# A change to a kernel

A Trainium2 kernel in raw Bass. Each change is traced through the code before it is run; then its result is given, and at the end why.

## The inputs

From the reference program:

~~~python
D_MODEL = 1024
BATCH = 1
SEQ = 256
DEPTH = 2
HEAD_DIM = 64
HG_HEADS = 4
HG_WIDTH = HG_HEADS * HEAD_DIM
HG_CHUNK = 64
ATT_HEADS = 8
ATT_KV_HEADS = 2
ATT_WIDTH = ATT_HEADS * HEAD_DIM
ATT_KV_WIDTH = ATT_KV_HEADS * HEAD_DIM
WINDOW = 128
ROPE_THETA = 10000.0
SG_GROUPS = 4
SG_WIDTH = SG_GROUPS * HEAD_DIM
SG_CHUNK = 128
MIX_WIDTH = HG_WIDTH + ATT_WIDTH + SG_WIDTH
IN_SPLITS = (HG_WIDTH, HG_WIDTH, HG_WIDTH, HG_WIDTH,
             ATT_WIDTH, ATT_KV_WIDTH, ATT_KV_WIDTH,
             SG_WIDTH, SG_WIDTH)
IN_WIDTH = sum(IN_SPLITS)
D_FF = 2816
PLE_DIM = 256
N_NORMS = 8
EPS = 1e-6
MASK_VALUE = -1e30
LB_FLOOR = 1e-30
N_META = 16
N_A_LAYERS = DEPTH // 2
N_B_LAYERS = DEPTH - N_A_LAYERS
CONV_W = 3
N_HEADS = 8
QK_NOPE_DIM = 128
QK_ROPE_DIM = 64
V_DIM = 128
Q_RANK = 384
KV_RANK = 256
Q_BLOCK = 128
N_GROUPS = 8
EXPERTS_PER_GROUP = 8
N_EXPERTS = N_GROUPS * EXPERTS_PER_GROUP
TOP_K_IN_GROUP = 2
D_EXPERT = 256
EXPERT_BLOCK = 128
NORM_EPS = 1e-6
def setup_inputs(seed=0):
    out = dict(first_inputs(seed))
    for name, value in second_inputs(seed + 1).items():
        if name != "x":
            out[name + "_2"] = value
    return out
def setup_inputs(seed=0):
    import zlib
    import numpy as np
    out = dict(_drawn_inputs(seed))
    spreads = {}
    factors = {'attn_sinks': 4.041,
     'norm_mix_g_2': 3.59,
     'norm_ffn_g_2': 3.805,
     'kv_norm_g_2': 8.0,
     'ckv_norm_g_2': 8.0,
     'cq_norm_g_2': 8.0,
     'final_norm_g_2': 2.827}
    for name, (base, spread) in spreads.items():
        noise = np.random.default_rng([zlib.crc32(name.encode()), seed]).standard_normal(out[name].shape)
        drawn = base * np.exp(spread * noise) if base else spread * noise
        out[name] = __import__('jax').numpy.asarray(drawn.astype(out[name].dtype))
    for name, factor in factors.items():
        out[name] = (out[name] * factor).astype(out[name].dtype)
    return out
~~~

## The kernel

This version passes the check below. Parts that the changes do not touch are left out, as marked.

~~~python
from contextlib import ExitStack
import numpy as np
import concourse.bass as bass
from concourse import mybir
F32 = mybir.dt.float32
I32 = mybir.dt.int32
ALU = mybir.AluOpType
ACT = mybir.ActivationFunctionType
AX = mybir.AxisListType
P = 128
D = 1024
KD = D // P
SEQ = 256
DEPTH = 2
META = 16
T2 = META + SEQ
EPS = 1e-6
SLOTS = 4
UNIT = 6144
# ... lines 20 to 23 left out
HD = 64
LN_FLOOR = float(np.log(np.float32(1e-30)))
NG = 8
NE = 64
# ... lines 28 to 33 left out
Q_RANK = 384
KV_RANK = 256
ROPE2 = 64
NH2 = 8
# ... lines 38 to 43 left out
def const_table():
    p = np.arange(P)[:, None].astype(np.float64)
    c = np.arange(P)[None, :].astype(np.float64)
    parts, at, n = [], {}, 0
# ... lines 48 to 50 left out
        at[name] = (n, a.shape[1])
# ... lines 52 to 88 left out
def expert_parts(gate, up, down):
# ... lines 90 to 92 left out
    dn = down.reshape(layers, experts, 2, P, D).transpose(0, 1, 3, 2, 4).reshape(layers, experts, 1, P, PART)
    return np.ascontiguousarray(np.concatenate([gu, dn], 2))
def w_out_rows(w):
    heads = w[:, 256:768].reshape(DEPTH, 2, 4, HD, D).transpose(0, 2, 1, 3, 4).reshape(DEPTH, 512, D)
# ... lines 97 to 111 stand in the diff
    ang = (np.arange(T2, dtype=np.float32)[None, :] * inv[np.arange(P) % 32][:, None]).astype(np.float32).astype(np.float64)
    sign = np.where(np.arange(P) % ROPE2 < 32, -1.0, 1.0)[:, None]
    return np.concatenate([np.cos(ang), np.sin(ang) * sign], 1).astype(np.float32)
def row_starts(shapes):
    at, n = {}, 0
    for name in ROWS2:
        at[name] = n
# ... lines 119 to 156 left out
        self.attT_ready = sem("attT_ready")
# ... lines 158 to 160 left out
        self.roped = sem("roped")
# ... lines 162 to 187 left out
        self.conv_ready = sem("conv_ready")
        self.h2_half = sem("h2_half")
# ... lines 190 to 194 left out
        self.out_done = sem("out_done")
        self.strips_done = sem("strips_done")
        self.strips_copied = sem("strips_copied")
        self.const2_loaded = sem("const2_loaded")
        self.final_loaded = sem("final_loaded")
        self.mla_down_done = sem("mla_down_done")
# ... lines 201 to 203 left out
        self.mla_copied = sem("mla_copied")
        self.mla_products = sem("mla_products")
        self.mla_roped = sem("mla_roped")
        self.mla_scores = sem("mla_scores")
# ... lines 208 to 234 left out
def build(nc, A, out):
    ctx = ExitStack()
    with ctx:
        def sb(name, shape, dt=F32):
            return ctx.enter_context(nc.sbuf_tensor(name, shape, dt))
        S = Semaphores(lambda name: ctx.enter_context(nc.semaphore(name)))
        S_mla = [ctx.enter_context(nc.semaphore(f"mla_loaded{i}")) for i in range(5)]
        unit_loaded = [ctx.enter_context(nc.semaphore(f"unit_loaded{i}")) for i in range(SLOTS)]
        unit_free = [ctx.enter_context(nc.semaphore(f"unit_free{i}")) for i in range(SLOTS)]
        ring = sb("ring", [P, SLOTS, UNIT])
        h = sb("h", [P, 3, D])
        xn = sb("xn", [P, 3, D])
        xT = sb("xT", [P, KD, T2])
# ... lines 248 to 252 left out
        arena = sb("arena", [P, ARENA])
        PS = ctx.enter_context(nc.psum_tensor("PS", [P, 8, 512], F32))
# ... lines 255 to 257 left out
        def cst(name):
            o, n = CONST_AT[name]
            return const2[:, o:o + n] if name in SECOND else const[:, o:o + n]
# ... lines 261 to 289 left out
        def take(at, shape):
            n = int(np.prod(shape))
            assert at + n <= ARENA, (at, shape)
            v = arena[:, at:at + n]
            if len(shape) == 2:
                v = v.rearrange("p (a b) -> p a b", a=shape[0])
            elif len(shape) == 3:
                v = v.rearrange("p (a b c) -> p a b c", a=shape[0], b=shape[1])
            elif len(shape) == 4:
                v = v.rearrange("p (a b c d) -> p a b c d", a=shape[0], b=shape[1], c=shape[2])
            return v
# ... lines 301 to 329 left out
        def xcol(t):
            return slice(META + P * t, META + P * (t + 1)) if t < 2 else slice(0, META)
# ... lines 332 to 382 left out
        def tile2(v):
            return v.rearrange("p (a b) -> p a b", a=2)
        def slot_w(slot, k, w):
            return ring[:, slot, 0:k * w].rearrange("p (k w) -> p k w", k=k)
# ... lines 387 to 395 left out
        def several(name, n):
            return [[ctx.enter_context(nc.semaphore(f"moe{i}_{name}{j}")) for j in range(n)] for i in range(DEPTH)]
        slot_free = several("slot_free", SLOTS)
# ... lines 399 to 404 left out
        convT = take(2180, [KD, T2])
        rb3, rb3sq = arena[:, 4400:4400 + T2], arena[:, 4672:4672 + T2]
        diag3 = take(4944, [3, P])
        strips = take(5328, [2, 512])
        conv_out_a = take(6352, [10, 512])
        conv_out_b = rowsf[:, 1024:4096].rearrange("p (k n) -> p k n", k=6)
        def conv_out(n, k):
            if n == 0:
                return conv_out_a[:, k, :]
            return conv_out_a[:, 8 + k, :] if k < 2 else conv_out_b[:, k - 2, :]
        wr = take(11704, [KD, NG + NE])
# ... lines 416 to 444 left out
        rope_rows_ = take(0, [2, T2])
        rsb, ksb, qsb = [arena[:, 544 + T2 * i:544 + T2 * (i + 1)] for i in range(3)]
        latsq = take(1360, [5, T2])
        ropetmp = take(2720, [2, 2, T2])
        ckvT = take(3808, [2, T2])
        cqT = take(4352, [3, T2])
        krT = arena[:, 5296:5296 + T2]
        qrT = take(5568, [NH2 // 2, T2])
# ... lines 453 to 467 stand in the diff
            return v.rearrange("p (h k) -> p h k", k=META)
        def mla_weights(sp, groups):
            def load(n, dst, src, pieces):
                w = src.shape[1] // pieces
                for i in range(pieces):
# ... lines 473 to 484 stand in the diff
                    sp.dma_start(slot_w(n, KD, 512)[:, a:a + 4], wo[:, a:a + 4, 512 * n:512 * (n + 1)]).then_inc(S_mla[4], 16)
        MLA_LOADS = [2, 2, 2, 3, 4]
        def mla_spread(pe, n):
# ... lines 488 to 500 left out
        def mla_pe(pe):
            mm = nc.tensor.matmul
            for t in range(2):
# ... lines 504 to 520 stand in the diff
                    mla_spread(pe, 1)
            pe.wait_ge(S_mla[1], 16 * MLA_LOADS[1])
            down(dq, xT, 0, 4)
# ... lines 524 to 528 left out
            item = 0
            def bank_of():
                nonlocal item
                if item >= 4:
                    pe.wait_ge(S.mla_copied, item - 3)
                item += 1
                return (item - 1) % 4
            pe.wait_ge(S.mla_latents, 2)
            pe.wait_ge(S_mla[2], 16 * MLA_LOADS[2])
# ... lines 538 to 545 left out
            for t in range(3):
                w = META if t == 2 else P
                for hf in range(2):
                    b = bank_of()
                    for k in range(2):
                        last = mm(PS[0:w, b, :], lhsT=ckvT[:, k, xcol(t)], rhs=ukv[:, k, 4 * hf:4 * hf + 4, P:2 * P],
                                  start=k == 0, stop=k == 1)
# ... lines 553 to 591 stand in the diff
                pe.wait_ge(S.xn_ready, PROBS0 + s + 1)
                if p is None:
                    for hd in range(NH2):
                        c = slice(hd * META, (hd + 1) * META)
                        last = nc.tensor.transpose(PS[0:META, b, c], prob_meta[:, c], ident[0:META, 0:META])
                else:
                    for i in range(2):
                        for c in keys(t)[1]:
                            ck = META if c == 2 else P
                            last = nc.tensor.transpose(PS[0:ck, b + i, c * P:(c + 1) * P], prob[s % 4][:, i, xcol(c)], ident)
                last.then_inc(S.mla_probs_turned, 1)
            def outputs(s):
# ... lines 604 to 609 left out
                else:
                    pieces = keys(t)[1]
                    for i in range(2):
                        hd = 2 * p + i
                        for n_, c in enumerate(pieces):
                            ck = META if c == 2 else P
# ... lines 616 to 642 stand in the diff
            for u, (t, n) in enumerate(((0, 0), (0, 1), (1, 0), (1, 1))):
                act.wait_ge(S.h2T_vec, H2T_VEC[2] + u + 1)
                h2_copied(2, u + 1, t, n, 4 + u, cols("norm_mix_g_2", 8, 8))
            for u, (t, n) in enumerate(((0, 0), (0, 1), (1, 0), (1, 1))):
                h2_square(2, u + 1, t, n)
# ... lines 648 to 663 stand in the diff
                for hf in range(2):
# ... lines 665 to 672 stand in the diff
                if p is None:
                    a_.activation(prob_meta, prob_meta, ACT.Exp).then_inc(S.mla_probs, 1)
                    return
                nk = keys(t)[0]
                for i in range(2):
                    last = a_.activation(prob[s % 4][:, i, 0:nk], prob[s % 4][:, i, 0:nk], ACT.Exp,
                                         bias=sneg[:, b + i:b + i + 1], accum_out=ssum[:, b + i:b + i + 1])
                last.then_inc(S.mla_probs, 1)
            def probs_copied(s):
                (t, p), b = STEPS[s], bank_set(s)
                act.wait_ge(S.mla_probs_turned, s + 1)
                if p is None:
                    a_.activation(probT_meta, PS[0:META, b, 0:NH2 * META], ACT.Copy).then_inc(S.mla_probsT, 1)
                    return
                nx = len(keys(t)[1]) - 1
                a_.activation(probT[s % 4][:, :, 0:nx, :], PS[:, b:b + 2, 0:nx * P].rearrange("p i (c q) -> p i c q", q=P), ACT.Copy)
                a_.activation(probT[s % 4][0:META, :, 2, :], PS[0:META, b:b + 2, 2 * P:3 * P], ACT.Copy).then_inc(S.mla_probsT, 1)
            def outputs_copied(s):
                (t, p), b = STEPS[s], bank_set(s)
                act.wait_ge(S.mla_pv, s + 1)
                if p is None:
                    a_.activation(xT[:, :, 0:META], meta_heads(PS[:, b + 1, 0:NH2 * META]), ACT.Copy).then_inc(S.attT_ready, 1)
# ... lines 695 to 706 stand in the diff
            v_, settle = nc.vector, dve.drain
            kv_gain = cols("kv_norm_g_2", 8)
            for u, (t, n) in enumerate(((0, 0), (0, 1), (1, 0), (1, 1))):
# ... lines 710 to 722 left out
            def latent_rstd(n, width, r):
# ... lines 724 to 726 left out
                dve.drain().then_inc(S.ms_ready, 1)
                dve.wait_ge(S.rstd_ready, r + 1)
            v_.tensor_scalar(eps_ms, ms[:, 0:3], EPS, None, ALU.mult)
# ... lines 730 to 738 stand in the diff
            v_.tensor_tensor(krT, krT, rsb, ALU.mult)
            latent_rstd(2, KV_RANK, 31)
            diagonal()
# ... lines 742 to 747 left out
            diagonal()
            spread(5, qsb)
            settle()
# ... lines 751 to 761 stand in the diff
            def masked(s):
                (t, p), b, c = STEPS[s], bank_set(s), 2 * (s % 4)
                dve.wait_ge(S.mla_scores, s + 1)
# ... lines 765 to 776 left out
                nk = keys(t)[0]
# ... lines 778 to 784 left out
            def scaled(s):
# ... lines 786 to 795 left out
                    return
                nk = keys(t)[0]
                pv = prob[s % 4][:, :, 0:nk]
# ... lines 799 to 810 stand in the diff
                v = ring[:, i, :].rearrange("p (s k f) -> p s k f", s=3, k=KD)
                load(16, i, [(v[:, s], bcu[:, :, s * D + 256 * i:s * D + 256 * (i + 1)]) for s in range(3)])
            w = A["conv_w_out_2"][0].rearrange("(k p) f -> p k f", p=P)
            sp.wait_ge(S.h_upd, 9)
            for a, b in ((0, 3), (3, 6), (6, 8)):
                sp.dma_start(conv_out_a[:, a:b], w[:, a:b, 0:512]).then_inc(S.final_loaded, 16)
            sp.dma_start(conv_out_a[:, 8:10], w[:, 0:2, 512:1024]).then_inc(S.final_loaded, 16)
            for a, b in ((2, 5), (5, 8)):
                sp.dma_start(conv_out_b[:, a - 2:b - 2], w[:, a:b, 512:1024]).then_inc(S.final_loaded, 16)
# ... lines 820 to 822 left out
        def experts(sp, i):
            def part(e, j, n):
                src = A["expert_parts"][i][e]
                return sp.dma_start(ring[:, j, PART * n:PART * (n + 1)], src[:, n].rearrange("o p w -> p (o w)"))
            def gate_up(e, j, half):
                part(e, j, half).then_inc(gu_loaded[i][half], 16)
            def down(e, j):
                part(e, j, 2).then_inc(M[i].dn_loaded, 16)
            for pair in ((0, 1), (2, 3)) if i == 0 else ((2, 3), (0, 1)):
                for j in pair:
                    sp.wait_ge(slot_free[i][j], 1)
# ... lines 834 to 838 left out
            sp.wait_ge(M[i].routed, 1)
# ... lines 840 to 855 left out
        H2_HALF = {1: 0, 2: 5, 3: 10, 4: 15}
# ... lines 857 to 859 left out
        def h2_copied(b, turned_at, t, n, bank, gain):
            act = nc.scalar
            act.wait_ge(S.h2_turned, H2_TURNED[b] + turned_at)
            for k in range(4):
                last = act.activation(xT[:, 4 * n + k, xcol(t)], PS[:, bank, k * P:(k + 1) * P], ACT.Copy,
                                      scale=gain[:, 4 * n + k:4 * n + k + 1])
            last.then_inc(S.h2T_act, 1)
        def h2_square(b, half_at, t, n):
            act = nc.scalar
            if half_at is not None:
                act.wait_ge(S.h2_half, H2_HALF[b] + half_at)
            pr, c = (META, slice(0, D)) if t == 2 else (P, slice(512 * n, 512 * n + 512))
            return act.activation(xn[0:pr, t, c], h[0:pr, t, c], ACT.Square, scale=1.0 / 32, accum_out=ssq[0:pr, n, t:t + 1])
        def meta_copied(dve, b, turned_at, bank, outs):
            dve.wait_ge(S.h2_turned, H2_TURNED[b] + turned_at)
            for dst, gain in outs:
                last = nc.vector.tensor_tensor(dst[:, :, 0:META], PS[:, bank, 0:KD * META].rearrange("p (k w) -> p k w", w=META),
                                               gain.unsqueeze(2).to_broadcast([P, KD, META]), ALU.mult)
            last.then_inc(S.h2T_vec, 1)
        def last_quarter(dve, b, turned_at, gain):
            dve.wait_ge(S.h2_turned, H2_TURNED[b] + turned_at)
            nc.vector.tensor_tensor(xT[:, 4:8, xcol(1)], PS[:, 3, :].rearrange("p (k w) -> p k w", w=P),
                                    gain[:, 4:8].unsqueeze(2).to_broadcast([P, 4, P]), ALU.mult).then_inc(S.h2T_vec, 1)
# ... lines 883 to 886 left out
        def h2_turn(b, t, n, bank, half_at):
            pe = nc.tensor
            if b:
                pe.wait_ge(S.h2_half, H2_HALF[b] + half_at)
            if t == 2:
                for k in range(KD):
                    last = pe.transpose(PS[:, bank, k * META:(k + 1) * META], h[0:META, 2, k * P:(k + 1) * P], ident[0:META, 0:META])
            else:
# ... lines 895 to 942 stand in the diff
            pe.wait_ge(S.h2T_vec, H2T_VEC[b] + 1)
            logits(2)
            pe.wait_ge(S.h2T_act, H2T_ACT[b] + 3)
# ... lines 946 to 949 left out
        def out_act(act, i, gain):
            b = 2 * i + 1
            act.wait_ge(S.strips_done, 4 * i + 4)
            nc.scalar.activation(strips, PS[:, 4:6, :], ACT.Copy).then_inc(S.strips_copied, 1)
# ... lines 954 to 977 stand in the diff
            act.dma_start(const2, A["const_table2"]).then_inc(S.const2_loaded, 16)
            router_loads(act, 0)
            gain = cols("norm_mix_g_2", 8)
# ... lines 981 to 990 left out
            for t in range(2):
                act.wait_ge(S.h2_half, H2_HALF[4] + t + 1)
                a_.activation(xn[:, t, :], h[:, t, :], ACT.Square, scale=1.0 / 32, accum_out=ssq[:, 0, t:t + 1]).then_inc(S.h2_sq, 1)
        def router_loads(act, i):
            with nc.allow_non_contiguous_dma(reason="short rows"):
                act.dma_start(wr[:, :, 0:NG], A["w_grp_2"][i].rearrange("(k p) f -> p k f", p=P)).then_inc(M[i].router_loaded, 16)
                act.dma_start(gk, A["norm_ffn_g_2"][i].rearrange("(p k) -> p k", k=KD)).then_inc(M[i].router_loaded, 16)
            act.dma_start(wr[:, :, NG:], A["w_exp_2"][i].rearrange("(k p) f -> p k f", p=P)).then_inc(M[i].router_loaded, 16)
        def moe_act(act, i, r):
# ... lines 1000 to 1002 left out
            act.drain()
# ... lines 1004 to 1026 left out
        def second_vec(dve, rstd):
            v_, settle = nc.vector, dve.drain
            v_.memset(zp[:, :, 0:2], 0.0)
            gain = cols("norm_mix_g_2", 8)
# ... lines 1031 to 1067 left out
        def moe_vec(dve, i, r):
# ... lines 1069 to 1107 left out
            tmp = e1.rearrange("p t (e g) -> p t e g", e=8)
# ... lines 1109 to 1244 left out
            for t, banks in ((0, 6), (1, 0), (2, 2))[0:3 - i]:
# ... lines 1246 to 1250 left out
                else:
                    w = META if t == 2 else P
                    v_.tensor_tensor(tile2(h[0:w, t, :]), tile2(h[0:w, t, :]), PS[0:w, banks:banks + 2, :],
                                     ALU.add).then_inc(S.h2_half, 1)
        def second_pe(pe, loaded, dense):
# ... lines 1256 to 1262 left out
            for x in range(KD):
                slot, j, b = x // 2, x % 2, x % 2
# ... lines 1265 to 1267 left out
                if x >= 2:
                    pe.wait_ge(S.conv_ready, x - 1)
# ... lines 1270 to 1277 left out
                            spread_ = mm(PS[:, 7, xcol(t)], lhsT=cst("ones")[0:r, :], rhs=diag3[0:r, t, 0:r], start=True, stop=True)
                        spread_.then_inc(S.r_done, 1)
                last.then_inc(S.conv_products, 1)
                if j == 1:
# ... lines 1282 to 1291 stand in the diff
            for k in range(kk):
                last = nc.tensor.matmul(PS[0:rows_, bank, at:at + width], lhsT=src[:, k, xcol(t)], rhs=w[:, k, 0:width],
                                        start=k == 0, stop=k == kk - 1)
            return last
        def moe_pe(pe, i):
# ... lines 1297 to 1320 left out
            mm(PS[:, 7, 0:32], lhsT=cst("ones")[0:NE, :], rhs=cmpe[0:NE, :], start=True, stop=True).then_inc(M[i].pe_step, 1)
# ... lines 1322 to 1381 left out
        def _(sp):
# ... lines 1383 to 1385 left out
            def load(use, slot, parts):
                assert len(parts) == 3
                sp.wait_ge(unit_free[slot], use + 1)
                for dst, src in parts:
                    sp.dma_start(dst, src).then_inc(unit_loaded[slot], 16)
# ... lines 1391 to 1393 left out
            def kparts(slot, w, c0, n, splits=(0, 3, 6, 8)):
                dst = slot_w(slot, KD, n)
                src = w.rearrange("o (k p) f -> p (o k) f", p=P)
# ... lines 1397 to 1404 left out
            def ffn(l, u0, gu, down):
                gu, down = A[gu][bass.ds(l, 1)], A[down][bass.ds(l, 1)]
# ... lines 1407 to 1483 left out
        def _(act):
# ... lines 1485 to 1517 left out
            def mixer(l):
# ... lines 1519 to 1533 left out
                def exps(i):
                    act.wait_ge(S.scores_ready, 3 * l + i + 1)
                    h0, st = (0, (sneg, ssink, ssum, sden)) if i < 2 else (4, None)
                    if i:
                        st = (stats1[1], stats1[2], stats1[3], stats1[4])
                    neg, sink, total, den = st
                    n = 8 if i == 0 else 4
                    for hd in range(n):
                        c = slice(h0 + hd, h0 + hd + 1)
                        a_.activation(probs[i][:, hd, :], probs[i][:, hd, :], ACT.Exp, bias=neg[:, c], accum_out=total[:, c])
                    a_.activation(den[:, h0:h0 + n], sink[:, h0:h0 + n], ACT.Exp).then_inc(S.probs_ready, 1)
                def probs_copied(i):
                    act.wait_ge(S.probs_turned, 3 * l + i + 1)
                    b = (0, 5, 0)[i]
                    a_.activation(pT_[i].rearrange("p j q -> p (j q)") if i == 0 else pT_[i].rearrange("p j c q -> p (j c q)"),
                                  PS[:, b:b + 2, :].rearrange("p a b -> p (a b)"), ACT.Copy).then_inc(S.probsT_ready, 1)
# ... lines 1550 to 1633 left out
            for name in ROWS2:
# ... lines 1635 to 1637 left out
                src = ap.rearrange(f"{dims} (k c) -> ({dims} k) c", c=P) if dims else ap.rearrange("(k c) -> k c", c=P)
# ... lines 1639 to 1659 left out
        def _(dve):
# ... lines 1661 to 1669 left out
            def post(l, i, n0, factor, src, made=None):
# ... lines 1671 to 1673 left out
                def half(v, u):
# ... lines 1675 to 1736 left out
            def mixer(l):
# ... lines 1738 to 1829 left out
                def scaled(i):
                    n, h0, w = ((8, 0, P), (4, 0, 2 * P), (4, 4, 2 * P))[i]
                    total, den, inv = (ssum, sden, srden) if i == 0 else stats1[3:6]
                    hs = slice(h0, h0 + n)
                    dve.wait_ge(S.probs_ready, 3 * l + i + 1)
                    v_.tensor_tensor(inv[:, hs], total[:, hs], den[:, hs], ALU.add)
                    settle()
                    v_.reciprocal(inv[:, hs], inv[:, hs])
                    settle()
                    v_.tensor_tensor(probs[i], probs[i], inv[:, hs].unsqueeze(2).to_broadcast([P, n, w]),
                                     ALU.mult).then_inc(S.probs_scaled, 1)
# ... lines 1841 to 1905 left out
            def ple(l):
                dve.wait_ge(S.proj_done, l + 1)
                def half(u):
# ... lines 1909 to 1948 left out
        def _(pe):
# ... lines 1950 to 1968 left out
            def ffn(l, m, u0, n, with_p=False):
                def gate_up(f, local):
                    unit = u0 + local // 2
                    slot = unit % SLOTS
# ... lines 1973 to 1983 left out
                def down_part(local, t, n, first=False, final=False):
                    slot, j = (u0 + local // 2) % SLOTS, local % 2
# ... lines 1986 to 1989 left out
                def down(f, local, first=False):
# ... lines 1991 to 2027 left out
            def mixer(l):
# ... lines 2029 to 2089 left out
                def scores(i):
# ... lines 2091 to 2094 left out
                    nk = P if i == 0 else 2 * P
                    qs = slice(0, P) if i == 0 else slice(P, 2 * P)
                    for n in range(8 if i == 0 else 4):
                        g, j = (n % 2, n // 2) if i == 0 else (i - 1, n)
                        r = slice(64 * g, 64 * g + 64)
                        at = 4 * g + j if i == 0 else j
# ... lines 2101 to 2103 left out
                def probs_turn(i):
                    pe.wait_ge(S.probs_scaled, 3 * l + i + 1)
                    b = (0, 5, 0)[i]
                    p = probs[i].rearrange("p h k -> p (h k)")
                    for n in range(8):
                        last = nc.tensor.transpose(PS[:, b + n // 4, (n % 4) * P:(n % 4 + 1) * P], p[:, n * P:(n + 1) * P], ident)
                    last.then_inc(S.probs_turned, 1)
# ... lines 2111 to 2279 left out
~~~

## The check

Each version is built for the chip and then run in the instruction-level simulator with its race detector on. The run must end, and the outputs must be finite and agree with the reference within bounds. A version can fail by a data race, a semaphore race, a deadlock, NaN or inf, wrong values, a read of memory that it has not written, or a refusal by the build. The simulator fills memory that was never written with NaN and refuses most reads of bytes that still belong to an earlier tile. The race detector takes semaphore waits and drains, with what follows from them, as order. Queue order serves between TensorE's matmuls and transposes, except in the row-tile case below; on another engine it does not order a compute instruction's write after an earlier compute instruction's read, whatever the distance. It also counts as data races, when nothing orders them, two engines on one PSUM bank and 32-partition quadrant, reads included; two matmuls from different row tiles of one tiling mode into one bank and quadrant; and two Pool instructions in which different Q7 cores both read or both write the same 16 partitions, the cores being counted from each operand's start partition. A wait on an engine's compute instruction covers its earlier compute instructions. Most reads of SBUF or PSUM bytes last written under another tensor's name are refused, padding included.

## Change 1, to the kernel above

~~~diff
--- before.py
+++ after.py
@@ -97,15 +97,11 @@
     return np.ascontiguousarray(np.concatenate([w[:, 0:256], heads, w[:, 768:1024]], 1))
 def by_partition(w, k):
     return np.ascontiguousarray(w.reshape(k, P, -1).transpose(1, 0, 2).reshape(P, -1))
-def swapped(w):
-    half = w.shape[-1] // 2
-    return np.concatenate([w[..., half:], w[..., :half]], -1)
 def mla_parts(dkv, dq, ukv, uq):
     rope = dkv[:, KV_RANK:]
-    down = np.concatenate([dkv[:, :KV_RANK], rope, rope, swapped(rope), swapped(rope)], 1)
+    down = np.concatenate([dkv[:, :KV_RANK], rope, rope], 1)
     heads = uq.reshape(Q_RANK, NH2, P + ROPE2)
-    ropes = heads[:, :, P:]
-    up = np.concatenate([x.reshape(Q_RANK, -1) for x in (heads[:, :, :P], ropes, swapped(ropes))], 1)
+    up = np.concatenate([x.reshape(Q_RANK, -1) for x in (heads[:, :, :P], heads[:, :, P:])], 1)
     return by_partition(down, KD), by_partition(dq, KD), by_partition(ukv, 2), by_partition(up, 3)
 def rope_rows():
     inv = np.float32(10000.0) ** (-np.arange(0, ROPE2, 2, dtype=np.float32) / np.float32(ROPE2))
@@ -453,15 +449,16 @@
         val = take(6656, [3, NH2 * P])
         diagm = take(9728, [3, P])
         knT, qnT = xT2, xT
-        prob = [take(544 * i, [2, T2]) for i in range(4)]
-        probT = [take(2176 + 768 * i, [2, 3, P]) for i in range(4)]
+        prob = [take(10112 + 544 * i, [2, T2]) for i in range(4)]
+        probT = [take(at, [2, 3, P]) for at in (544, 1312, 2720, 3488)]
         eps_ms = small[:, 192:195]
         mtop, msum = stats1[0], stats1[1]
-        STEPS = [(2, None)] + [(t, p) for t in range(2) for p in range(4)]
+        STEPS = [(t, p) for t in range(2) for p in range(4)]
+        STEPS.insert(7, (2, None))
         NS = len(STEPS)
         PROBS0, OUT0, PAIR0 = 2 * DEPTH, 2 * DEPTH, 3 * DEPTH
         def bank_set(s):
-            return 2 * ((s + 3) % 4)
+            return 2 * (s % 2 if s < 4 else (s - 2) % 3)
         def keys(t):
             return {0: (META + P, [0, 2]), 1: (T2, [0, 1, 2])}[t]
         def meta_heads(v):
@@ -473,12 +470,12 @@
                     sp.dma_start(dst[:, w * i:w * (i + 1)], src[:, w * i:w * (i + 1)]).then_inc(S_mla[n], 16)
             for half in range(2):
                 sp.wait_ge(gu_used[0][half], groups * GROUP)
-            load(0, ring[:, 0, 0:4096], A["mla_dkv"], 2)
+            load(0, ring[:, 0, 0:3072], A["mla_dkv"], 2)
             load(1, ring[:, 1, 0:3072], A["mla_dq"], 2)
             load(2, ring[:, 2, 0:4096], A["mla_ukv"], 2)
             sp.wait_ge(M[0].dn_used, groups * 2 * GROUP)
-            load(3, ring[:, 3, :], A["mla_uq"], 3)
-            sp.wait_ge(S.mla_down_done, 7)
+            load(3, ring[:, 3, 0:4608], A["mla_uq"], 3)
+            sp.wait_ge(S.mla_down_done, 6)
             wo = A["w_o_2"][0].rearrange("(k p) f -> p k f", p=P)
             for n in range(2):
                 for a in (0, 4):
@@ -504,17 +501,17 @@
                 for n in range(2):
                     h2_turn(2, t, n, 4 + 2 * t + n, 2 * t + n + 1)
             h2_turn(2, 2, 0, 3, 5)
-            dkv = ring[:, 0, 0:4096].rearrange("p (k f) -> p k f", k=KD)
+            dkv = ring[:, 0, 0:3072].rearrange("p (k f) -> p k f", k=KD)
             dq = ring[:, 1, 0:3072].rearrange("p (k f) -> p k f", k=KD)
             ukv = ring[:, 2, 0:4096].rearrange("p (k h f) -> p k h f", k=2, h=NH2)
-            uq = ring[:, 3, :].rearrange("p (k f) -> p k f", k=3)
+            uq = ring[:, 3, 0:4608].rearrange("p (k f) -> p k f", k=3)
             def down(w, src, m, bank):
                 for k in range(KD):
                     last = mm(PS[:, bank, 0:T2], lhsT=w[:, k, m * P:(m + 1) * P], rhs=src[:, k, :], start=k == 0, stop=k == KD - 1)
                 last.then_inc(S.mla_down_done, 1)
             pe.wait_ge(S_mla[0], 16 * MLA_LOADS[0])
             pe.wait_ge(S.h2T_vec, H2T_VEC[2] + 5)
-            for m in range(4):
+            for m in range(3):
                 down(dkv, xT2, m, m)
                 if m == 1:
                     pe.wait_ge(S.h2T_act, H2T_ACT[2] + 4)
@@ -553,39 +550,48 @@
                     last.then_inc(S.mla_products, 1)
             pe.wait_ge(S.mla_latents, 3)
             pe.wait_ge(S_mla[3], 16 * MLA_LOADS[3])
-            for pair in range(NH2 // 2):
+            pe.drain().then_inc(slot_free[1][2], 1)
+            def q_rope(pair):
                 if pair >= 2:
                     pe.wait_ge(S.mla_roped, pair - 1)
-                for turn in range(2):
-                    c0 = D + 512 * turn + pair * P
-                    for k in range(3):
-                        last = mm(PS[:, 4 + 2 * (pair % 2) + turn, 0:T2], lhsT=uq[:, k, c0:c0 + P], rhs=cqT[:, k, :],
-                                  start=k == 0, stop=k == 2)
+                for k in range(3):
+                    last = mm(PS[:, 6 + pair % 2, 0:T2], lhsT=uq[:, k, D + pair * P:D + (pair + 1) * P], rhs=cqT[:, k, :],
+                              start=k == 0, stop=k == 2)
                 last.then_inc(S.qk_turned, 1)
-            for hd in range(NH2):
-                b = bank_of()
+            def q_head(hd):
+                if hd >= 2:
+                    pe.wait_ge(S.mla_copied, KV_ITEMS + hd - 1)
                 for k in range(3):
-                    last = mm(PS[:, b, 0:T2], lhsT=uq[:, k, hd * P:(hd + 1) * P], rhs=cqT[:, k, :], start=k == 0, stop=k == 2)
+                    last = mm(PS[:, 4 + hd % 2, 0:T2], lhsT=uq[:, k, hd * P:(hd + 1) * P], rhs=cqT[:, k, :], start=k == 0, stop=k == 2)
                 last.then_inc(S.mla_products, 1)
-            assert item == MLA_ITEMS
-            for slot in (2, 3):
-                pe.drain().then_inc(slot_free[1][slot], 1)
-            pe.wait_ge(S.mla_copied, MLA_ITEMS)
-            pe.wait_ge(S.mla_roped, NH2 // 2)
+            def queries(pair):
+                q_rope(pair)
+                q_head(2 * pair)
+                q_head(2 * pair + 1)
             def scores(s):
                 (t, p), b = STEPS[s], bank_set(s)
-                if s >= 4:
-                    pe.wait_ge(S.attT_ready, OUT0 + s - 3)
-                for i in range(NH2 if p is None else 2):
-                    hd = i if p is None else 2 * p + i
-                    r = slice(64 * (hd % 2), 64 * (hd % 2) + 64)
-                    if p is None:
-                        nk, o = META, PS[0:META, b + hd % 2, hd // 2 * META:(hd // 2 + 1) * META]
-                    else:
-                        nk = keys(t)[0]
-                        o = PS[:, b + i, 0:nk]
-                    mm(o, lhsT=qnT[:, hd, xcol(t)], rhs=knT[:, hd, 0:nk], start=True, stop=False)
-                    last = mm(o, lhsT=qrT[r, hd // 2, xcol(t)], rhs=krT[r, 0:nk], start=False, stop=True)
+                if s < 4:
+                    pe.wait_ge(S.mla_copied, KV_ITEMS + 2 * s + 2)
+                    pe.wait_ge(S.mla_roped, s + 1)
+                if s in (2, 3):
+                    pe.wait_ge(S.attT_ready, OUT0 + s - 1)
+                elif s == 4:
+                    pe.wait_ge(S.mla_copied, MLA_ITEMS)
+                elif s > 4:
+                    pe.wait_ge(S.attT_ready, OUT0 + s - 2)
+                if p is None:
+                    for hd in range(NH2):
+                        r = slice(64 * (hd % 2), 64 * (hd % 2) + 64)
+                        o = PS[0:META, b + hd % 2, hd // 2 * META:(hd // 2 + 1) * META]
+                        mm(o, lhsT=qnT[:, hd, xcol(t)], rhs=knT[:, hd, 0:META], start=True, stop=False)
+                        last = mm(o, lhsT=qrT[r, hd // 2, xcol(t)], rhs=krT[r, 0:META], start=False, stop=True)
+                else:
+                    nk = keys(t)[0]
+                    for i in range(2):
+                        mm(PS[:, b + i, 0:nk], lhsT=qnT[:, 2 * p + i, xcol(t)], rhs=knT[:, 2 * p + i, 0:nk], start=True, stop=False)
+                    for i in range(2):
+                        r = slice(64 * i, 64 * i + 64)
+                        last = mm(PS[:, b + i, 0:nk], lhsT=qrT[r, p, xcol(t)], rhs=krT[r, 0:nk], start=False, stop=True)
                 last.then_inc(S.mla_scores, 1)
             def probs_turn(s):
                 (t, p), b = STEPS[s], bank_set(s)
@@ -616,27 +622,63 @@
                             last = mm(PS[:, b, i * P:(i + 1) * P], lhsT=val[0:ck, c, hd * P:(hd + 1) * P],
                                       rhs=probT[s % 4][0:ck, i, c, :], start=n_ == 0, stop=n_ == len(pieces) - 1)
                 last.then_inc(S.mla_pv, 1)
-            def projected(n):
-                pe.wait_ge(S_mla[4], 16 * MLA_LOADS[4])
-                pe.wait_ge(S.attT_ready, OUT0 + 6)
-                for k in range(KD):
-                    last = mm(PS[:, n, :], lhsT=xT[:, k, xcol(0)], rhs=slot_w(n, KD, 512)[:, k, :], start=k == 0, stop=k == KD - 1)
-                last.then_inc(S.out_done, 1)
-            for s in range(3):
-                scores(s)
-            for s in range(NS):
-                if s:
-                    outputs(s - 1)
+            def projected(t, n, pair):
+                pe.wait_ge(S.attT_ready, OUT0 + STEPS.index((t, pair)) + 1)
+                if pair == 0:
+                    if t == 0:
+                        pe.wait_ge(S_mla[4], 16 * MLA_LOADS[4])
+                        pe.wait_ge(S.mla_roped, NH2 // 2)
+                    else:
+                        pe.wait_ge(S.h2_half, H2_HALF[3] + n + 1)
+                for k in (2 * pair, 2 * pair + 1):
+                    last = mm(PS[:, 6 + n, :], lhsT=xT[:, k, xcol(t)], rhs=slot_w(n, KD, 512)[:, k, :], start=k == 0, stop=k == KD - 1)
+                if pair == 3:
+                    last.then_inc(S.out_done, 1)
+            queries(0)
+            queries(1)
+            scores(0)
+            queries(2)
+            scores(1)
+            probs_turn(0)
+            q_rope(3)
+            q_head(6)
+            outputs(0)
+            q_head(7)
+            pe.drain().then_inc(slot_free[1][3], 1)
+            probs_turn(1)
+            scores(2)
+            for s in range(2, 6):
+                projected(0, 0, s - 2)
+                outputs(s - 1)
+                projected(0, 1, s - 2)
+                scores(s + 1)
                 probs_turn(s)
-                if s + 3 < NS:
-                    scores(s + 3)
-                if s >= 6 and s < 8:
-                    projected(s - 6)
-            outputs(NS - 1)
-            pe.wait_ge(S.attT_ready, OUT0 + NS)
-        MLA_ITEMS = 2 * NH2 + 6
-        prob_meta = prob[0][0:META, :, :].rearrange("p a b -> p (a b)")[:, 0:NH2 * META]
-        probT_meta = probT[0][0:META, 0, 0, :]
+            for s in (6, 7):
+                projected(1, 0, s - 6)
+                outputs(s - 1)
+                projected(1, 1, s - 6)
+                scores(s + 1)
+                probs_turn(s)
+            for n in range(2):
+                projected(1, n, 2)
+            outputs(7)
+            for n in range(2):
+                h2_turn(3, 0, n, 2 + n, n + 1)
+            probs_turn(8)
+            pe.wait_ge(S.attT_ready, OUT0 + 8)
+            meta_strips(xT, lambda n, k: slot_w(n, KD, 512)[:, k, :])
+            outputs(8)
+            projected(1, 0, 3)
+            pe.drain().then_inc(slot_free[1][0], 1)
+            meta_fold(1, 0)
+            projected(1, 1, 3)
+            pe.drain().then_inc(slot_free[1][1], 1)
+            h2_turn(3, 2, 0, 6, 4)
+            h2_turn(3, 1, 0, 0, 3)
+        KV_ITEMS = NH2 + 6
+        MLA_ITEMS = KV_ITEMS + NH2
+        prob_meta = prob[3][0:META, :, :].rearrange("p a b -> p (a b)")[:, 0:NH2 * META]
+        probT_meta = probT[3][0:META, 0, 0, :]
         def mla_act(act):
             a_ = nc.scalar
             act.dma_start(rope_rows_, A["mla_rope"].rearrange("p (a b) -> p a b", a=2)).then_inc(S.const2_loaded, 16)
@@ -648,16 +690,19 @@
             h2_square(2, 5, 2, 0).then_inc(S.h2_sq, 1)
             for m in range(5):
                 bank = m if m < 2 else 2 + m
-                act.wait_ge(S.mla_down_done, bank + 1)
+                act.wait_ge(S.mla_down_done, m + 1 if m < 2 else m + 2)
                 a_.activation(latsq[:, m, :], PS[:, bank, 0:T2], ACT.Square).then_inc(S.mla_lat_copied, 1)
                 if m == 1:
                     router_loads(act, 1)
             item = 0
             def copy(dst, w, cols_):
                 nonlocal item
+                bank = item % 4 if item < KV_ITEMS else 4 + (item - KV_ITEMS) % 2
                 act.wait_ge(S.mla_products, item + 1)
-                a_.activation(dst, PS[0:w, item % 4, 0:cols_], ACT.Copy).then_inc(S.mla_copied, 1)
+                a_.activation(dst, PS[0:w, bank, 0:cols_], ACT.Copy).then_inc(S.mla_copied, 1)
                 item += 1
+            def q_copied(hd):
+                copy(qnT[:, hd, :], P, T2)
             for hd in range(NH2):
                 copy(knT[:, hd, :], P, T2)
             for t in range(3):
@@ -665,8 +710,6 @@
                     w = META if t == 2 else P
                     copy(val[0:w, t, hf * 512:(hf + 1) * 512], w, 512)
             act.preload_act_table_set("exp_and_others")
-            for hd in range(NH2):
-                copy(qnT[:, hd, :], P, T2)
             def exps(s):
                 (t, p), b = STEPS[s], 2 * (s % 4)
                 act.wait_ge(S.mla_masked, s + 1)
@@ -695,12 +738,23 @@
                 else:
                     a_.activation(xT[:, 2 * p:2 * p + 2, xcol(t)], PS[:, b, 0:2 * P].rearrange("p (i q) -> p i q", q=P),
                                   ACT.Copy).then_inc(S.attT_ready, 1)
+            for hd in range(4):
+                q_copied(hd)
             exps(0)
+            q_copied(4)
+            q_copied(5)
             exps(1)
-            for s in range(NS):
+            probs_copied(0)
+            q_copied(6)
+            outputs_copied(0)
+            q_copied(7)
+            probs_copied(1)
+            exps(2)
+            outputs_copied(1)
+            for s in range(2, NS):
                 probs_copied(s)
-                if s + 2 < NS:
-                    exps(s + 2)
+                if s + 1 < NS:
+                    exps(s + 1)
                 outputs_copied(s)
             act.dma_start(rows[:, 3, :], A["final_norm_g_2"].unsqueeze(0).to_broadcast([P, D])).then_inc(S.final_loaded, 16)
         def mla_vec(dve):
@@ -730,9 +784,13 @@
             diagonal()
             spread(1, rsb).then_inc(S.mla_latents, 1)
             dve.wait_ge(S.const2_loaded, 48)
-            dve.wait_ge(S.mla_down_done, 4)
-            for i in range(2):
-                v_.tensor_tensor(ropetmp[:, 0, i, :], PS[:, 2 + i, 0:T2], rope_rows_[:, i, :], ALU.mult)
+            dve.wait_ge(S.mla_down_done, 3)
+            def turned_by(tmp, bank):
+                v_.tensor_tensor(tmp[:, 0, :], PS[:, bank, 0:T2], rope_rows_[:, 0, :], ALU.mult)
+                for j in range(4):
+                    a, b = 32 * j, 32 * (j ^ 1)
+                    v_.tensor_tensor(tmp[a:a + 32, 1, :], PS[b:b + 32, bank, 0:T2], rope_rows_[a:a + 32, 1, :], ALU.mult)
+            turned_by(ropetmp[:, 0], 2)
             settle()
             v_.tensor_tensor(krT, ropetmp[:, 0, 0, :], ropetmp[:, 0, 1, :], ALU.add)
             settle()
@@ -751,11 +809,10 @@
             for k in range(3):
                 last = v_.scalar_tensor_tensor(cqT[:, k, :], PS[:, 4 + k, 0:T2], cols("cq_norm_g_2", 1, k), qsb, ALU.mult, ALU.mult)
             last.then_inc(S.mla_latents, 1)
-            for pair in range(NH2 // 2):
+            def roped(pair):
                 dve.wait_ge(S.qk_turned, PAIR0 + pair + 1)
                 tmp = ropetmp[:, pair % 2]
-                for i in range(2):
-                    v_.tensor_tensor(tmp[:, i, :], PS[:, 4 + 2 * (pair % 2) + i, 0:T2], rope_rows_[:, i, :], ALU.mult)
+                turned_by(tmp, 6 + pair % 2)
                 settle()
                 v_.tensor_tensor(qrT[:, pair, :], tmp[:, 0, :], tmp[:, 1, :], ALU.add).then_inc(S.mla_roped, 1)
             scale = (P + ROPE2) ** -0.5
@@ -799,12 +856,23 @@
                 v_.reciprocal(srden[:, c:c + 2], ssum[:, c:c + 2])
                 settle()
                 v_.tensor_tensor(pv, pv, srden[:, c:c + 2].unsqueeze(2).to_broadcast([P, 2, nk]), ALU.mult).then_inc(S.xn_ready, 1)
+            roped(0)
+            roped(1)
             masked(0)
+            roped(2)
             masked(1)
-            for s in range(NS):
+            scaled(0)
+            roped(3)
+            scaled(1)
+            masked(2)
+            for s in range(2, NS):
                 scaled(s)
-                if s + 2 < NS:
-                    masked(s + 2)
+                if s == 5:
+                    out_added(dve, 1, 1, 0, 0)
+                if s + 1 < NS:
+                    masked(s + 1)
+                if s == 5:
+                    out_added(dve, 1, 2, 0, 1)
         def second_weights(sp, load):
             bcu = A["conv_w_in_2"][0].rearrange("(k p) f -> p k f", p=P)
             for i in range(4):
@@ -895,48 +963,49 @@
                 for k in range(4):
                     last = pe.transpose(PS[:, bank, k * P:(k + 1) * P], h[:, t, (4 * n + k) * P:(4 * n + k + 1) * P], ident)
             last.then_inc(S.h2_turned, 1)
-        def out_projection(pe, i, src, w, slots):
+        def meta_strips(src, w):
+            for n in range(2):
+                for c in range(2):
+                    for j in range(4):
+                        last = nc.tensor.matmul(PS[32 * j:32 * j + 32, 4 + n, :], lhsT=src[:, 2 * j + c, 0:32], rhs=w(n, 2 * j + c),
+                                                start=c == 0, stop=c == 1)
+                        if n == c == 1:
+                            last.then_inc(S.strips_done, 1)
+        def meta_fold(i, bank):
+            pe = nc.tensor
+            pe.wait_ge(S.const2_loaded, 32)
+            pe.wait_ge(S.strips_copied, i + 1)
+            for n in range(2):
+                last = pe.matmul(PS[0:META, bank + n, :], lhsT=cst("fold"), rhs=strips[:, n, :], start=True, stop=True)
+            last.then_inc(S.out_done, 1)
+        def conv_projection(pe):
             mm = nc.tensor.matmul
-            b = 2 * i + 1
             def products(t, n, ks):
                 for k in ks:
-                    last = mm(PS[:, 2 * t + n, :], lhsT=src[:, k, xcol(t)], rhs=w(n, k), start=k == 0, stop=k == KD - 1)
+                    last = mm(PS[:, 2 * t + n, :], lhsT=convT[:, k, xcol(t)], rhs=conv_out(n, k), start=k == 0, stop=k == KD - 1)
                 return last
+            for n in range(2):
+                products(0, n, range(KD - 1))
+            pe.wait_ge(S.conv_ready, KD)
+            for n in range(2):
+                products(0, n, [KD - 1]).then_inc(S.out_done, 1)
+            meta_strips(convT, conv_out)
+            products(1, 0, range(KD)).then_inc(S.out_done, 1)
+            meta_fold(0, 6)
+            for n in range(2):
+                h2_turn(1, 0, n, n, n + 1)
+            products(1, 1, range(4))
+            h2_turn(1, 2, 0, 6, 4)
+            h2_turn(1, 1, 0, 2, 3)
+            products(1, 1, range(4, KD)).then_inc(S.out_done, 1)
+        def router_products(pe, i):
+            b = 2 * i + 1
             def logits(t, ks=range(KD)):
                 r = META if t == 2 else P
                 for k in ks:
-                    last = mm(PS[0:r, 4, t * (NG + NE):(t + 1) * (NG + NE)], lhsT=xT[:, k, xcol(t)], rhs=wr[:, k, :],
-                              start=k == 0, stop=k == KD - 1)
+                    last = nc.tensor.matmul(PS[0:r, 4, t * (NG + NE):(t + 1) * (NG + NE)], lhsT=xT[:, k, xcol(t)], rhs=wr[:, k, :],
+                                            start=k == 0, stop=k == KD - 1)
                 return last
-            if i == 0:
-                for n in range(2):
-                    products(0, n, range(KD - 1))
-                pe.wait_ge(S.conv_ready, KD)
-                for n in range(2):
-                    products(0, n, [KD - 1]).then_inc(S.out_done, 1)
-            for n in range(2):
-                for c in range(2):
-                    for j in range(4):
-                        last = mm(PS[32 * j:32 * j + 32, 4 + n, :], lhsT=src[:, 2 * j + c, 0:32], rhs=w(n, 2 * j + c),
-                                  start=c == 0, stop=c == 1)
-                        if n == c == 1:
-                            last.then_inc(S.strips_done, 1)
-            products(1, 0, range(KD)).then_inc(S.out_done, 1)
-            if slots:
-                pe.drain().then_inc(slot_free[i][slots[0]], 1)
-            pe.wait_ge(S.const2_loaded, 32)
-            pe.wait_ge(S.strips_copied, i + 1)
-            for n in range(2):
-                last = mm(PS[0:META, 6 + n, :], lhsT=cst("fold"), rhs=strips[:, n, :], start=True, stop=True)
-            last.then_inc(S.out_done, 1)
-            for n in range(2):
-                h2_turn(b, 0, n, n, n + 1)
-            products(1, 1, range(4))
-            h2_turn(b, 2, 0, 6, 4)
-            h2_turn(b, 1, 0, 2, 3)
-            products(1, 1, range(4, KD)).then_inc(S.out_done, 1)
-            if slots:
-                pe.drain().then_inc(slot_free[i][slots[1]], 1)
             pe.wait_ge(M[i].router_loaded, 48)
             pe.wait_ge(S.h2T_act, H2T_ACT[b] + 2)
             logits(0)
@@ -954,24 +1023,28 @@
             for n in range(2):
                 h2_square(b, n + 1, 0, n)
             for n in range(2):
-                h2_copied(b, n + 1, 0, n, n, gain)
+                h2_copied(b, n + 1, 0, n, 2 * i + n, gain)
             h2_square(b, 3, 1, 0)
             h2_square(b, 4, 2, 0)
-            h2_copied(b, 4, 1, 0, 2, gain)
+            h2_copied(b, 4, 1, 0, 2 - 2 * i, gain)
             h2_square(b, 5, 1, 1).then_inc(S.h2_sq, 1)
+        OUT_BANK = [{(0, 0): 0, (0, 1): 1, (1, 0): 2, (1, 1): 3}, {(0, 0): 6, (0, 1): 7, (1, 0): 6, (1, 1): 7}]
+        FOLD_BANK = [6, 0]
+        def out_added(dve, i, count, t, n):
+            dve.wait_ge(S.out_done, 5 * i + count)
+            c = slice(512 * n, 512 * n + 512)
+            nc.vector.tensor_tensor(h[:, t, c], h[:, t, c], PS[:, OUT_BANK[i][t, n], :], ALU.add).then_inc(S.h2_half, 1)
         def out_vec(dve, i, gain):
-            v_ = nc.vector
-            b = 2 * i + 1
-            for u, (t, n) in enumerate(((0, 0), (0, 1), (1, 0))):
-                dve.wait_ge(S.out_done, 5 * i + u + 1)
-                c = slice(512 * n, 512 * n + 512)
-                v_.tensor_tensor(h[:, t, c], h[:, t, c], PS[:, 2 * t + n, :], ALU.add).then_inc(S.h2_half, 1)
+            if i == 0:
+                out_added(dve, i, 1, 0, 0)
+                out_added(dve, i, 2, 0, 1)
+            out_added(dve, i, 3, 1, 0)
             dve.wait_ge(S.out_done, 5 * i + 4)
-            v_.tensor_tensor(tile2(h[0:META, 2, :]), tile2(h[0:META, 2, :]), PS[0:META, 6:8, :], ALU.add).then_inc(S.h2_half, 1)
-            meta_copied(dve, b, 3, 6, [(xT, gain)])
-            dve.wait_ge(S.out_done, 5 * i + 5)
-            v_.tensor_tensor(h[:, 1, 512:D], h[:, 1, 512:D], PS[:, 3, :], ALU.add).then_inc(S.h2_half, 1)
-            last_quarter(dve, b, 5, gain)
+            f = FOLD_BANK[i]
+            nc.vector.tensor_tensor(tile2(h[0:META, 2, :]), tile2(h[0:META, 2, :]), PS[0:META, f:f + 2, :], ALU.add).then_inc(S.h2_half, 1)
+            meta_copied(dve, 2 * i + 1, 3, 6, [(xT, gain)])
+            out_added(dve, i, 5, 1, 1)
+            last_quarter(dve, 2 * i + 1, 5, gain)
         def second_act(act):
             a_ = nc.scalar
             act.wait_ge(S.h_upd, 9)
@@ -1282,10 +1355,11 @@
                     pe.drain().then_inc(slot_free[0][slot], 1)
             pe.wait_ge(S.final_loaded, 112)
             pe.wait_ge(S.conv_ready, KD - 1)
-            out_projection(pe, 0, convT, conv_out, ())
+            conv_projection(pe)
+            router_products(pe, 0)
             moe_pe(pe, 0)
             mla_pe(pe)
-            out_projection(pe, 1, xT, lambda n, k: slot_w(n, KD, 512)[:, k, :], (0, 1))
+            router_products(pe, 1)
             moe_pe(pe, 1)
         def dense_rows(src, w, bank, t, width, kk, at=0):
             rows_ = META if t == 2 else P
~~~

### Trace

1. The hunks in order:
- `mla_parts`: drops the swapped columns. `down` is 256+128 = 384 wide, `up` is 1024+512 = 1536 wide.
- Layout: `prob` moves to arena 10112 + 544·i. `probT` moves to 544, 1312, 2720, 3488. `STEPS` puts the meta step at index 7. `bank_set` gets a new formula.
- Loads: slot 0 takes 3072 words and slot 3 takes 4608. The `mla_down_done` threshold is 6.
- `mla_pe`: three `down(dkv…)` products, then `q_rope` in banks 6/7, `q_head` in banks 4/5, new `scores` waits, `projected` in banks 6/7, and an interleaved schedule with strips, fold and h2 turns.
- `mla_act`: thresholds `m + 1`/`m + 2`, copy banks, interleaved copies.
- `mla_vec`: `turned_by` swaps quadrants while reading PSUM. `roped`, `scaled` and `masked` are interleaved with `out_added`.
- `out_projection` splits into `meta_strips`, `meta_fold`, `conv_projection` and `router_products`. `out_act`/`out_vec` get new banks.

2. Weight shapes. `by_partition(down, 8)` gives 8·384 = 3072 words, matching `ring[:, 0, 0:3072]`. `up` gives 3·1536 = 4608. Rope columns start at D = 1024, and pair 3 ends at 1536. The shapes agree.

3. Does `turned_by` reproduce the swapped product? For j = 0..3, b = 32, 0, 96, 64. Row 0 gets source row 32 times sin·(−1), and row 32 gets source row 0 times +sin. The old swapped columns gave the same. Each instruction has one PSUM input and one SBUF input. The quadrant rule on paired inputs that the Trainium skill states under "Two Vector instructions with no wait between them" concerns two SBUF inputs, so neither the refusal nor the hang applies.

4. Down counts: dkv m = 0,1,2 gives 1,2,3; dq gives 4,5,6. ScalarE for m = 2,3,4 reads banks 4,5,6 and waits 4,5,6. VectorE waits 3 for bank 2. The load of w_o waits 6. These match.

5. Score banks by s: 0,2,0,2,4,0,2,4,0. s=2 waits OUT0+1 and s=3 waits OUT0+2, so the earlier owners are evacuated. s=4 takes bank 4 after `MLA_ITEMS` copies. s=5 waits OUT0+3 (step 2, bank 0), s=6 waits OUT0+4 (step 3, bank 2), s=7 waits OUT0+5 (step 4, bank 4), and s=8 waits OUT0+6 (step 5, bank 0). All closed by those waits.

6. Output banks 6/7: the first projection waits `mla_roped` 4, so VectorE has finished with both. The t=1 projection waits `H2_HALF[3] + n + 1`, incremented by `out_added(dve, 1, n+1, 0, n)`. At s=5 VectorE waits for `out_done` from `projected(0,0,3)`, which needs attT of step 3; ScalarE delivers that after `exps(4)`, whose input `masked(4)` came earlier. The second add comes after `masked(6)` and needs `projected(0,1,3)`, issued before `scores(6)`. No cycle appears.

7. Tail banks: `h2_turn(3,0,n,2+n)` uses banks 2,3 after `projected(1,n,2)` waited OUT0+7, which is step 6. Strips use banks 4,5 after OUT0+8. The fold uses banks 0,1 after OUT0+9 (step 8). `h2_turn(3,2,0,6,4)` needs half 4, after the VectorE adds of bank 6 and of the fold; bank 0 for (1,0) is then free. ScalarE reads `2 - 2 * i` = 0 and `2 * i + n` = 2,3, as turned.

8. Could ScalarE overwrite xT columns 16:32 while strips read `src[:, 2*j+c, 0:32]`? `out_act` first waits `strips_done` 4·i+4, on the last strips. That closes it.

9. `probT` places. probT[0] and probT[1] cover 544..2080, over rsb/ksb/qsb and latsq; all are finished before the third latent increment and the rope products. probT[2] covers 2720..3488 in ropetmp; ScalarE writes it only after the turn of step 2, which follows `scaled(2)`, itself after `roped(3)` on VectorE. probT[3] covers 3488..4256, into ckvT, whose readers ended before `KV_ITEMS` copies. Closed.

10. `prob` places: 10112, 10656, 11200, 11744, each 544 long. prob[3] spans 11744..12288. `diagm` ends at 9728+384 = 10112, so it is clear. What else is in the arena there? `wr = take(11704, [KD, NG + NE])` has 8·72 = 576 words: 11704..12280. It shares 11744..12280 with prob[3], 536 words per partition. Before the change prob ended at 2176.

11. Is `wr` live then? `mla_act` still has, at m == 1, `router_loads(act, 1)`, whose DMAs write `wr[:, :, 0:NG]` and `wr[:, :, NG:]` and increment `M[1].router_loaded`. The printed wait is `pe.wait_ge(M[i].router_loaded, 48)` in `router_products`, after the whole of `mla_pe`. Steps 3 and 7 use prob[3] in between: `exps(3)` writes `prob[s % 4]` from ScalarE, and `scaled(3)` writes `pv` from VectorE. Issuing the DMA earlier on the ScalarE queue does not mean its data has landed; the Trainium skill's DMA page makes the full completion count the order. So the DMA's writes and the prob[3] accesses touch the same bytes with nothing printed ordering them.

12. Even if the DMA landed long before, `logits` would read probabilities as router weights, giving wrong routing. With the detector on, the unordered write pair is met earlier, at step 3.

13. Could `take` refuse 12288? `ARENA` is left out; wr proves only at least 12280. An assertion is possible only if it lies in the eight words between. Omitted lines might also hold another wait or rebind wr; nothing printed shows either.

14. Forecast: banks, counts and the schedule hold. The fault is prob[3] over wr while its load is in flight, first met as a data race around step 3. Wrong values rank behind it, and a build assertion is a lesser possibility.

Verdict before the run: it fails with a data race (chance of passing: 5 in 100).

### Result

The version failed with a data race.

~~~text
RaceCondition: Single-core race (core 0)
WRITE(arena) without proper synchronization with prior op WRITE(arena) that updates moe1_router_loaded to 16, but this WRITE only waited on moe1_router_loaded >= 0. The prior op is SDMA packets on HWDGE queue of Activation (qActDynamicHW) engines 0,1,2,3,4,5,6,7,8,9,10,11,12,13,14,15 (#15 on engine 0).
Prior Instruction I-1809 : ACT DMACopy out=[dt.float32@arena_set+11704:[[12288, 128], [72, 8], [1, 8]]] in=[dt.float32@w_grp_2_set+8192:[[8, 128], [1024, 8], [1, 8]]] queue=qActDynamicHW mode=Copy oob_is_err=True cce_op=AluOpType.bypass single_packet=False ant_dge_precooked=True  update:S[moe1_router_loaded]+=16
Current Instruction I-3459 : DVE TensorScalarPtr wait:S[mla_scores]>=4 out=[dt.float32@arena_set+11744:[[12288, 128], [272, 2], [1, 144]]] in=[dt.float32@PS_set+1024:[[4096, 128], [512, 2], [1, 144]], 0.07216878364870322, dt.float32@rows_set:[[4096, 128], [0, 2], [1, 144]]] op0=AluOpType.mult reverse0=False op1=AluOpType.add reverse1=False apply_transpose=False is_tensor_scalar_addr=False is_scalar_tensor_tensor=True is_tensor_tensor_scan=False negate_second_output=False 
~~~

## Trying a fix

Steps 10 and 11 found it: I-1809 loads `wr` at 11704; I-3459 is VectorE's `masked(3)` writing `prob[3]` at 11744. `prob[2]`, 11200..11744, also crosses `wr`, at step 6. Both need 544 words dead before step 2: 2080 (`latsq`) and 4352 (`cqT`).

~~~diff
--- before.py
+++ after.py
@@ -450,5 +450,5 @@
         diagm = take(9728, [3, P])
         knT, qnT = xT2, xT
-        prob = [take(10112 + 544 * i, [2, T2]) for i in range(4)]
+        prob = [take(at, [2, T2]) for at in (10112, 10656, 2080, 4352)]
         probT = [take(at, [2, 3, P]) for at in (544, 1312, 2720, 3488)]
         eps_ms = small[:, 192:195]
~~~

The four tiles now end at 10656, 11200, 2624 and 4896, clear of `wr`, of every `probT` and of `krT`. `masked(2)` and `masked(3)` wait for scores that TensorE issues after `q_head(7)`, so the reads of `latsq` and `cqT` are over. The remaining risk is a later fault in the tail that the race hid, or left-out scratch between 10112 and 11200; the printed counts and banks make both unlikely. Chance of passing: 84 in 100.

The patched version passed the check.

The run confirms that moving `prob[2]` and `prob[3]` off `wr` cures the race; the patched version was not run on a chip. No part of the change is given up. The 40 shared words of `prob[2]` were never reported by a run. "Both need 544 words dead before step 2" holds for `prob[2]` alone: `prob[3]` is first written at step 3. That the reads of `latsq` are over rests partly on lines that are left out.

## Why change 1 failed

The deciding rule comes from the message and the Trainium skill's DMA page: a DMA's target is settled once its full completion count has been waited for; that the DMA was issued does not settle it. VectorE had waited for nothing from this load, and the printed wait in `router_products` comes after `mla_pe`.

The earlier kernel had `wr` in the same place, but its `prob` ended at 2176, far below it.

A chip would be harmed: even a load that lands early is partly overwritten with probabilities before `logits` reads it, and one that lands while `prob[3]` is in use corrupts the scores or probabilities there (not run).

The trace in hindsight. The forecast was right, and steps 10 and 11 decided it. Step 10 counted only `prob[3]`; `prob[2]` also reached into `wr`, by 40 words once `keys(t)` covers all of `T2`.

Step 11 names `exps(3)` and `scaled(3)` as the writers. The message shows a VectorE write that waits on `mla_scores`, so it is the masking that meets the load first, from a line that is left out.

Step 13 rested on the unseen `ARENA`. The partition step of 12288 in the message equals the end of `prob[3]`, so `take` accepts it. The message also shows that no unseen wait or rebound `wr` ordered the two writes.

The wrong routing of step 12 would follow from the same overlap, which the patched version does not have.

To carry over. When scratch buffers move within a shared arena, add up each new span and compare it with every view live in that phase, including the target of a prefetch DMA that was issued early and is waited on only after the phase.
